# A change to a kernel

A Trainium2 kernel in raw Bass. Each change is traced through the code before it is run; then its result is given, and at the end why.

## The inputs

From the reference program:

~~~python
D_MODEL = 1024
BATCH = 1
SEQ = 512
DEPTH = 2
CHUNK = 64
Q_BLOCK = 128
EPS = 1e-6
NEG_INF = -1e30
MLA_HEADS = 8
QK_NOPE = 64
QK_ROPE = 32
V_HEAD = 64
Q_LORA = 256
KV_LORA = 128
ROPE_THETA = 10000.0
MLA_WIDTH = MLA_HEADS * V_HEAD
POOL_WINDOWS = (2, 4, 8, 16)
POOL_GROUPS = 4
POOL_GROUP_DIM = 64
POOL_WIDTH = POOL_GROUPS * POOL_GROUP_DIM
POOL_MAX_WIN = 16
SGU_BLOCK = 128
SGU_GROUPS = 4
SGU_GROUP_DIM = 64
SGU_WIDTH = SGU_GROUPS * SGU_GROUP_DIM
CONV_K = 3
CONV_WIDTH = 256
N_BRANCH = 4
D_FF = ((8 * D_MODEL + 3 * 256 - 1) // (3 * 256)) * 256
IN_SIZES = (Q_LORA, KV_LORA, QK_ROPE, POOL_WIDTH, SGU_WIDTH, SGU_WIDTH,
            CONV_WIDTH, CONV_WIDTH, CONV_WIDTH, N_BRANCH * D_MODEL)
IN_WIDTH = sum(IN_SIZES)
N_A = DEPTH // 2
N_B = DEPTH - N_A
LEFT_CHUNKS = 8
BAND = (LEFT_CHUNKS + 1) * CHUNK
PAD = LEFT_CHUNKS * CHUNK
D_RNN = D_MODEL
LRU_BLOCKS = 8
LRU_BW = D_RNN // LRU_BLOCKS
CONV_W = 4
LRU_C = 8.0
N_HEADS = 16
HEAD_DIM = D_MODEL // N_HEADS
def setup_inputs(seed=0):
    out = dict(first_inputs(seed))
    for name, value in second_inputs(seed + 1).items():
        if name != "x":
            out[name + "_2"] = value
    return out
def setup_inputs(seed=0):
    import zlib
    import numpy as np
    out = dict(_drawn_inputs(seed))
    spreads = {}
    factors = {'g_cq': 6.738,
     'g_ckv': 4.102,
     'a_norm_2': 4.298,
     'a_conv_b_2': 3.94,
     'a_b_gate_2': 8.0,
     'kv_norm_2': 8.0,
     'k_norm_2': 8.0,
     'b_norm_2': 8.0,
     'b_q_norm_2': 8.0,
     'b_rel_bias_2': 8.0}
    for name, (base, spread) in spreads.items():
        noise = np.random.default_rng([zlib.crc32(name.encode()), seed]).standard_normal(out[name].shape)
        drawn = base * np.exp(spread * noise) if base else spread * noise
        out[name] = __import__('jax').numpy.asarray(drawn.astype(out[name].dtype))
    for name, factor in factors.items():
        out[name] = (out[name] * factor).astype(out[name].dtype)
    return out
~~~

## The kernel

This version passes the check below. Parts that the changes do not touch are left out, as marked.

~~~python
import concourse.bass as bass
from concourse import mybir
from contextlib import ExitStack
F32 = mybir.dt.float32
F32R = mybir.dt.float32r
ALU = mybir.AluOpType
ACT = mybir.ActivationFunctionType
AX = mybir.AxisListType
P = 128
S = 512
D = 1024
DT = D // P
# ... lines 13 to 18 left out
UNIT = 8 * P
WSLOTS = 4
AHEAD = 2
L1 = 2
H1, NOPE, ROPE, VH = 8, 64, 32, 64
QK = NOPE + ROPE
FT = 22
CHUNKS = (8, 8, 6)
U_IN, U_SLOTS, U_YA, U_OUT = 18, 6 * H1 - 1, DT // 2, DT
U_FFN = 2 * FT + DT * len(CHUNKS)
U_LAYER = U_IN + U_SLOTS + U_YA + U_OUT + U_FFN
# ... lines 30 to 39 left out
B2 = L1 * U_LAYER
# ... lines 41 to 46 left out
VCOL, NV = {}, 0
# ... lines 48 to 50 left out
NORMS = {}
# ... lines 52 to 56 left out
    NORMS[_n] = (len(NORMS), _base, _pbase, _t, _pe)
# ... lines 58 to 61 left out
SPLIT, SRC, _at, _src = {}, {}, 0, 0
# ... lines 63 to 67 left out
    SPLIT[_n], SRC[_n] = _at, _src
    _at += _t
    _src += _t * _v
XDONE = {"post_mix0": 0, "post_ffn0": 8, "post_mix1": 16, "post_ffn1": 24, "a_out": 32, "mlp0": 40, "b_out": 48, "mlp1": 56}
def build(nc, xT, w_all, vecs, cossin, win_fix, pool_w, sgu_wT, sgu_b, sgu_g, bias2, outT):
# ... lines 73 to 81 left out
    KB = 1024
    X = at("X", [P, DT, S], F32, room(16 * KB))
    w_hi = at("w_hi", [P, WSLOTS, UNIT], F32R, room(WSLOTS * 4 * KB))
    ow = room(WSLOTS * 4 * KB)
    w_raw = at("w_raw", [P, WSLOTS, UNIT], F32, ow)
    w_lo = at("w_lo", [P, WSLOTS, UNIT], F32R, ow)
    oh = room(32 * KB)
    H_hi = at("H_hi", [P, DT, S], F32R, oh)
    H_lo = at("H_lo", [P, DT, S], F32R, oh + 16 * KB)
# ... lines 91 to 123 left out
    Dn = at("Dn", [P, DT, S], F32, o3)
# ... lines 125 to 134 left out
    ACC = at("ACC", [P, S], F32, og)
    SQ = at("SQ", [P, 2, S], F32, og + 2 * KB)
    G = at("G", [P, 3, S], F32, og)
    XS = at("XS", [P, 2, S], F32, room(4 * KB))
    V = at("V", [P, NV], F32, room(NV * 4))
    CS = at("CS", [P, S], F32, room(2 * KB))
    ident = at("ident", [P, P], F32, room(512))
    ones = at("ones", [P, P], F32, room(512))
# ... lines 143 to 148 left out
    st = at("st", [P, 2, 16], F32, room(128))
# ... lines 150 to 154 left out
    with ctx:
        ps = ctx.enter_context(nc.psum_tensor("ps", [P, 8, S], F32))
        def sem(n):
            return ctx.enter_context(nc.semaphore(n))
        w_loaded = [sem(f"w_loaded{i}") for i in range(WSLOTS)]
        w_hi_ready, w_lo_ready, w_used, unit_out = sem("w_hi_ready"), sem("w_lo_ready"), sem("w_used"), sem("unit_out")
        w_lo_half = sem("w_lo_half")
# ... lines 162 to 165 left out
        x_done = sem("x_done")
        sqp_ready, sq_summed = sem("sqp_ready"), sem("sq_summed")
        g_lin = sem("g_lin")
        gelu_in, cq_root = sem("gelu_in"), sem("cq_root")
        sq_ready, sq_added, ssum_ready, std_ready = sem("sq_ready"), sem("sq_added"), sem("ssum_ready"), sem("std_ready")
        src_ready = sem("src_ready")
        hi_ready = sem("hi_ready")
        lo_ready = sem("lo_ready")
# ... lines 174 to 176 left out
        br_mm, br_act, br_vec = sem("br_mm"), sem("br_act"), sem("br_vec")
        s_ready, max_ready, exp_done, s_free = sem("s_ready"), sem("max_ready"), sem("exp_done"), sem("s_free")
        p_ready, t_done, pt_a, pt_v, pv_done = sem("p_ready"), sem("t_done"), sem("pt_a"), sem("pt_v"), sem("pv_done")
        sig_done = sem("sig_done")
        merged, merged_hi, merged_lo = sem("merged"), sem("merged_hi"), sem("merged_lo")
        f_lin, f_act = sem("f_lin"), sem("f_act")
        lru_act, lru_vec = sem("lru_act"), sem("lru_vec")
        lru_mm, lru_sig, lru_tanh, lru_exp = sem("lru_mm"), sem("lru_sig"), sem("lru_tanh"), sem("lru_exp")
        rec_tap, lru_sq = sem("rec_tap"), sem("lru_sq")
# ... lines 186 to 191 stand in the diff
        bias_loaded = sem("bias_loaded")
        stored = sem("stored")
        def v(name, k=0, n=1):
            return V[:, VCOL[name] + k:VCOL[name] + k + n]
        def f(ap):
            return ap.bitcast(F32)
# ... lines 198 to 207 left out
            t = early[:, u, :] if u < 2 else early2 if u == 2 else probs2[:, u % 4, :]
            return t[:, c:c + n * w[s]]
        def kept_pair(u, s):
            return kept(u, s, 0, 2).rearrange("p (e c) -> p e c", e=2)
# ... lines 212 to 217 stand in the diff
            return ps[:, 4 + k, :] if k < 4 else rec[:, k, :]
        def spare(n):
            return ps[:, 4 + n % 4, :]
        def root_of(n):
            return spare(n) if n >= 4 else lru_t[:, n, :]
        def first_units(l):
            u = l * U_LAYER
            return dict(win=u, slots=u + U_IN, ya=u + U_IN + U_SLOTS, out=u + U_IN + U_SLOTS + U_YA,
                        ffn=u + U_IN + U_SLOTS + U_YA + U_OUT)
# ... lines 227 to 241 left out
        def part(l, h, n):
            return N_PART * l + 1 + S_PARTS[h] + n + 1
# ... lines 244 to 255 left out
        def _(eng):
# ... lines 257 to 273 left out
        def _(eng):
# ... lines 275 to 312 left out
        def _(act):
            def split_weights(u, c):
                if isinstance(u, int) and u >= NU:
                    return
                act.wait_ge(w_loaded[c % WSLOTS], (u - (c % WSLOTS)) * (16 // WSLOTS) + 16)
                nc.scalar.activation(w_hi[:, c % WSLOTS, :], w_raw[:, c % WSLOTS, :], ACT.Copy).then_inc(w_hi_ready, 1)
            def tick(u, c=None):
                split_weights(u + AHEAD, (u if c is None else c) + AHEAD)
            def norm_tile(name, src, ready, k, split, dst):
                n, b, pb, t, on_pe = NORMS[name]
                if ready is x_loaded:
                    act.wait_ge(x_loaded[k], 16)
                else:
# ... lines 326 to 333 stand in the diff
                    act.wait_ge(sq_added, b + k - 1)
                nc.scalar.activation(SQ[:, (b + k) % 2, :], src(k), ACT.Square).then_inc(sq_ready, 1)
                if split:
                    nc.scalar.activation(dst(k), src(k), ACT.Copy, scale=v(name, k)).then_inc(hi_ready, 1)
            def norm(name, src, ready, d, split=None, dst=None, meanwhile=None, by_token=False, after=None):
                n, b, pb, t, on_pe = NORMS[name]
                for k in range(t):
                    norm_tile(name, src, ready, k, split, dst)
                    if after:
                        after(k)
                norm_root(name, d, meanwhile, by_token)
            def norm_root(name, d, meanwhile=None, by_token=False):
                n, b, pb, t, on_pe = NORMS[name]
                if meanwhile:
                    meanwhile()
                act.wait_ge(ssum_ready, n + 1)
                if not on_pe:
                    act.wait_ge(sq_added, b + t)
                if by_token:
# ... lines 353 to 358 stand in the diff
                for k in range(DT):
                    tick(u0 + k)
                    if k:
                        tile(k - 1)
            H_dst = lambda k: H_hi[:, k, :]
            def split_src(name, t, dst, src):
                for k in range(t):
                    act.wait_ge(src_ready, SRC[name] + k + 1)
                    nc.scalar.activation(dst(k), src(k), ACT.Copy).then_inc(hi_ready, 1)
# ... lines 368 to 399 left out
            def gate(l, h, b):
                dst = G[:, b - 1, :] if b else G0[:, h, :]
                act.wait_ge(g_lin, l * 4 * DT + 4 * h + (b or 4))
                nc.scalar.activation(dst, dst, ACT.Sigmoid).then_inc(sig_done, 1)
            def slot(l, h):
# ... lines 405 to 414 left out
                for j in range(4):
                    w = P * (j + 1)
                    i = nc.scalar.activation(probs[:, off:off + w], score(j, 0, w), ACT.Exp, bias=st[:, g % 2, j:j + 1],
                                             scale=QK ** -0.5, accum_out=st[:, g % 2, 4 + j:5 + j])
# ... lines 419 to 439 left out
            def merge_hi(l, m):
                act.wait_ge(merged, l * DT + m + 1)
                nc.scalar.activation(M_hi[:, m, :], XS[:, m % 2, :], ACT.Copy).then_inc(merged_hi, 1)
            act.wait_ge(consts_loaded, 16)
            nc.scalar.activation(hn[:, 0, 0:1], v("eps"), ACT.Copy)
            for l in range(L1):
                U = first_units(l)
                w0 = U["win"]
                def layer_tables():
# ... lines 449 to 459 stand in the diff
                        act.wait_ge(x_loaded[k], 16)
                        nc.scalar.activation(H_hi[:, k, :], X[:, k, :], ACT.Copy, scale=v("pre_mix0", k)).then_inc(hi_ready, 1)
                    split_weights(1, 1)
                    norm("pre_mix0", lambda k: X[:, k, :], x_loaded, D, meanwhile=lambda: (tick(w0 + 1), tick(w0 + 2), layer_tables()),
                         after=lambda k: tick(U["win"]) if k == 3 else None)
                for u in range(w0 + 2 if l else w0 + 3, w0 + 4):
# ... lines 466 to 482 left out
                for t in range(2):
                    for q in range(2):
                        r = slice(64 * q, 64 * q + 64)
                        i = nc.scalar.activation(Y_hi[r, 4 + t, :], ps[r, POOL_BANK[2 * t + q], :], ACT.Copy,
                                                 scale=V[r, VCOL[f"pool_scale{l}"] + t:VCOL[f"pool_scale{l}"] + t + 1])
# ... lines 488 to 498 left out
                for m, u in enumerate((U["ya"], U["ya"] + 1, U["ya"] + 2, None, U["ya"] + 3, None, None, None)):
                    if u is not None:
                        tick(u)
                    merge_hi(l, m)
# ... lines 503 to 518 stand in the diff
                    for j in range(size):
                        e = off + j + l * FT
                        for q in range(2):
                            if 2 * j + q >= ticked:
                                tick(u0 + 2 * j + q if i is None else i * 24 + (u0 + 2 * j + q), u0 + 2 * j + q)
                        e = e if i is None else i * 8 + e
                        act.wait_ge(f_lin, e + 1)
                        nc.scalar.activation(fb[:, j % 2, :], fa[:, j % 2, :], ACT.Silu).then_inc(f_act, 1)
                        act.wait_ge(src_ready, e + (1 + SRC[f"ffn{l}"] - l * FT))
                        nc.scalar.activation(Y_hi[:, j, :], XS[:, j % 2, :], ACT.Copy).then_inc(hi_ready, 1)
                    for m in range(DT):
                        tick(u0 + 2 * size + m if i is None else i * 24 + (u0 + 2 * size + m), u0 + 2 * size + m)
                        if last and m:
                            post_square(f"post_ffn{l}", U["ffn"] + U_FFN - DT, m - 1)
                ffn(8, 0, U["ffn"], 0, 4)
                ffn(8, 0, U["ffn"], 1)
                if l == 0:
                    act.wait_ge(lru_vec, 1)
                    nc.scalar.activation(sp[:, 8:16], sp[:, 0:8], ACT.Exp).then_inc(lru_act, 1)
# ... lines 538 to 547 stand in the diff
            def gates(q):
                if q % 2:
                    act.wait_ge(w_used, U_GATE[q // 2] + 1)
                else:
                    act.wait_ge(lru_mm, q // 2 + 1)
# ... lines 553 to 718 left out
        def _(pe):
            MM = nc.tensor.matmul
            def three(out, wh, wl, xh, xl, start, stop):
                MM(out, wh, xh, start=start, stop=False)
                MM(out, wh, xl, start=False, stop=False)
                return MM(out, wl, xh, start=False, stop=stop)
            def unit(u, c, out, xh, xl, tiles, free, ready=None, squares=None, step=1, made=lo_ready):
                pe.wait_ge(w_lo_ready, u + 1)
                if free is not None:
                    pe.wait_ge(unit_out, free)
                s = c % WSLOTS
                for k in range(tiles):
                    if squares:
                        squares(k)
                    if ready is not None:
# ... lines 734 to 739 stand in the diff
                def product(u, k):
                    s = u % WSLOTS
                    return three(ps[:, s, :], w_hi[:, s, k * P:(k + 1) * P], w_lo[:, s, k * P:(k + 1) * P], xh(k), xl(k), k == 0, k == DT - 1)
                def tile(k):
                    pe.wait_ge(lo_ready, ready + k + 1)
                for k in range(wide):
                    tile(k)
                    for u in range(u0, u0 + n - (1 if k < late else 0)):
                        if late and k == late and u == u0 + n - 1:
                            pe.wait_ge(w_lo_ready, u0 + n)
                            pe.wait_ge(unit_out, u0 + n - 4)
                            for q in range(late):
                                product(u, q)
                        product(u, k)
                    if squares:
                        squares(k)
                for u in range(u0, u0 + n):
                    for k in range(wide, DT):
                        if u == u0:
                            tile(k)
                        m = product(u, k)
                        if u == u0 and squares:
                            squares(k)
                    m.then_inc(w_used, 1)
            Hh, Hl = (lambda k: H_hi[:, k, :]), (lambda k: H_lo[:, k, :])
            Yh, Yl = (lambda k: Y_hi[:, k, :]), (lambda k: Y_lo[:, k, :])
            Mh, Ml = (lambda k: M_hi[:, k, :]), (lambda k: M_lo[:, k, :])
# ... lines 767 to 807 stand in the diff
                    for i in range(j + 1):
                        c0 = col[i] + (j - i) * P
                        m = nc.tensor.transpose(ps[:, at[i], c0:c0 + P], probs_of(j)[:, i * P:(i + 1) * P], ident[:])
                m.then_inc(done, 1)
# ... lines 812 to 933 left out
            def attended(l):
                for q in range(U_YA):
                    u = first_units(l)["ya"] + q
                    pe.wait_ge(w_lo_ready, u + 1)
                    for e in range(2):
                        o = YA0 + 2 * q + e
                        freed(l, o)
                        for k in range(4):
                            if q == 0 and e == 0:
                                pe.wait_ge(lo_ready, SPLIT[f"att{l}"] + k + 1)
                            c0 = (4 * e + k) * P
                            m = three(ps[:, bank(o), :], w_hi[:, u % 4, c0:c0 + P], w_lo[:, u % 4, c0:c0 + P], Y_hi[:, k, :], Y_lo[:, k, :], k == 0, k == 3)
                        m.then_inc(w_used if e else part_mm, 1)
            pe.wait_ge(consts_made, 6)
            for _ in range(20):
                MM(ps[:, 5, 0:P], ones64[:], ident[:], start=True, stop=True)
            pe.wait_ge(consts_made, 12)
            for l in range(L1):
# ... lines 952 to 958 stand in the diff
                    gemm(w0 + 1, 2, Hh, Hl)
                    norm("pre_mix0")
                    gemm(w0 + 3, 2, Hh, Hl)
                norm(f"cq{l}")
                gemm(w0 + 5, 2, Hh, Hl)
                norm(f"ckv{l}")
                gemm(w0 + 7, 3, Hh, Hl)
                pe.wait_ge(unit_out, w0 + 8)
# ... lines 967 to 993 left out
                for i in range(4):
# ... lines 995 to 997 left out
                    MM(o, C_hi[:, 2, t], w_lo[:, u % 4, 0:S], start=False, stop=False)
                    m = MM(o, C_lo[:, 2, t], w_hi[:, u % 4, 0:S], start=False, stop=True)
                m.then_inc(w_used, 1)
                for h in range(H1):
                    slot(l, h)
# ... lines 1003 to 1024 stand in the diff
                if n < 4:
                    pe.wait_ge(unit_out, U_REC[4 + (n - B2) % 4] + 1)
                else:
                    pe.wait_ge(gelu_in, n - 3)
                unit(U_GELU[n], U_GELU[n], ps[:, n % 4, :], Hh, Hl, 8, None)
            def gates(q):
                u = U_GATE[q // 2]
                pe.wait_ge(w_lo_ready, u + 1)
# ... lines 1033 to 1087 left out
            def between(i, at=4):
                def one(k):
                    if k == at:
                        if i % 8 >= 2:
                            head_turn(i - 2)
                        if i % 8:
                            head_sums(i - 1)
                return one
            unit(UK, UK, ps[:, UK % 4, :], Hh, Hl, 8, UK - 3, SPLIT["kv_norm"])
            n, b, pb, t, on_pe = NORMS["kv_norm"]
# ... lines 1098 to 1106 left out
            for half in range(2):
                for q in range(4):
# ... lines 1109 to 1115 left out
                    for k in range(2):
# ... lines 1117 to 1123 left out
                        for i in range(4):
                            t = slice(i * P, (i + 1) * P)
                            first, last = q == 0 and k == 0, q == 3 and k == 1
# ... lines 1127 to 1152 left out
        def _(dve):
            VE = nc.vector
            links = [0]
            def link(ins):
                links[0] += 1
                ins.then_inc(chain, 1)
                dve.wait_ge(chain, links[0])
# ... lines 1160 to 1172 left out
            def add_squares(name, k):
                n, b, pb, t, on_pe = NORMS[name]
                dve.wait_ge(sq_ready, b + k + 1)
                if k == 0:
                    i = VE.tensor_copy(ACC[:], SQ[:, (b + k) % 2, :])
                else:
                    i = VE.tensor_tensor(ACC[:], ACC[:], SQ[:, (b + k) % 2, :], ALU.add)
                i.then_inc(sq_added, 1)
                dve.wait_ge(sq_added, b + k + 1)
            def root(name, dst):
                n, b, pb, t, on_pe = NORMS[name]
                dve.wait_ge(std_ready, n + 1)
                return VE.reciprocal(dst, SQ[:, 0 if on_pe else (b + t) % 2, :])
            def lo_gain(split, k, src, gain, hi, lo):
                dve.wait_ge(hi_ready, SPLIT[split] + k + 1)
                VE.scalar_tensor_tensor(lo, src, gain, f(hi), ALU.mult, ALU.subtract).then_inc(lo_ready, 1)
                dve.wait_ge(lo_ready, SPLIT[split] + k + 1)
            def x_lo(split, gain, k):
                lo_gain(split, k, X[:, k, :], v(gain, k), H_hi[:, k, :], H_lo[:, k, :])
            def norm_x(name, split):
                for k in range(DT):
                    x_lo(split, name, k)
# ... lines 1195 to 1214 stand in the diff
                VE.tensor_tensor(dst, ps[:, u % 4, :], RS[:], ALU.mult).then_inc(unit_out, 1)
                dve.wait_ge(unit_out, u + 1)
            def copy_out(u, dst):
                dve.wait_ge(w_used, u + 1)
                VE.tensor_copy(dst, ps[:, u % 4, :]).then_inc(unit_out, 1)
                dve.wait_ge(unit_out, u + 1)
# ... lines 1221 to 1236 left out
            def inverse(h):
                g = 2 * H1 + h
                dve.wait_ge(exp_done, g + 1)
                if h >= 2:
                    dve.wait_ge(t_done, g - 1)
                VE.reciprocal(st[:, g % 2, 12:16], st[:, g % 2, 4:8]).then_inc(inv_ready, 1)
                dve.wait_ge(inv_ready, h + 1)
# ... lines 1244 to 1292 left out
            def gate(l, h, b):
                u, o = slot_units(l, h)["g"][b], slot_outs(h)["g"][b]
                dst = G[:, b - 1, :] if b else G0[:, h, :]
# ... lines 1296 to 1299 left out
            def conv(l):
# ... lines 1301 to 1368 left out
            for l in range(L1):
                U = first_units(l)
                w0 = U["win"]
# ... lines 1372 to 1449 left out
                dve.wait_ge(w_used, w0 + UV1 + 1)
# ... lines 1451 to 1454 left out
                    slot(l, h)
                attended(l)
                for k in range(U_OUT - 1):
                    copy_out(U["out"] + k, Dn[:, k, :])
# ... lines 1459 to 1467 stand in the diff
                    e_ = (lambda c: c) if i is None else (lambda c: i * 8 + c)
                    for j in range(size):
                        dve.wait_ge(w_used, at_(u0 + 2 * j + 1))
                        VE.tensor_tensor(fa[:, j % 2, :], ps[:, (u0 + 2 * j) % 4, :], RS[:], ALU.mult).then_inc(f_lin, 1)
                        dve.wait_ge(f_lin, e_(l * FT + off + j + 1))
                        dve.sem_inc(unit_out, 1)
                        dve.wait_ge(w_used, at_(u0 + 2 * j + 2))
                        dve.wait_ge(f_act, e_(l * FT + off + j + 1))
                        lk(VE.tensor_tensor(XS[:, j % 2, :], fb[:, j % 2, :], ps[:, (u0 + 2 * j + 1) % 4, :], ALU.mult))
                        dve.sem_inc(unit_out, 1)
                        VE.tensor_tensor(XS[:, j % 2, :], XS[:, j % 2, :], RS[:], ALU.mult).then_inc(src_ready, 1)
                        k0 = SPLIT[f"ffn{l}"] + off + j + 1
                        dve.wait_ge(src_ready, e_(SRC[f"ffn{l}"] + off + j + 1))
# ... lines 1481 to 1487 stand in the diff
                            VE.tensor_copy(Dn[:, m, :], ps[:, c % 4, :]).then_inc(unit_out, 1)
                        else:
                            VE.tensor_tensor(Dn[:, m, :], Dn[:, m, :], ps[:, c % 4, :], ALU.add).then_inc(unit_out, 1)
                        dve.wait_ge(unit_out, at_(c + 1))
# ... lines 1492 to 1498 stand in the diff
                    VE.tensor_scalar(sp[:, 32:40], sp[:, 24:32], 0.0, None, ALU.max).then_inc(lru_vec, 1)
                    dve.wait_ge(lru_vec, 1)
                for i in range(2):
                    ffn(8, U["ffn"], i, 0, link)
                if l == 0:
                    dve.wait_ge(lru_act, 2)
                    link(VE.tensor_tensor(sp[:, 24:32], sp[:, 16:24], sp[:, 32:40], ALU.add))
                    link(VE.tensor_scalar(sp[:, 32:40], sp[:, 24:32], 8.0, None, ALU.mult))
# ... lines 1507 to 1513 stand in the diff
                dve.wait_ge(unit_out, U_REC[k] + 1)
                if k == 6:
                    dve.sem_inc(unit_out, 1)
            def conv(k):
                dve.wait_ge(rec_tap, k + 1)
                for j in (2, 1):
                    link(VE.scalar_tensor_tensor(tapped(k), recp[:, k, j:j + S], v("a_conv", 8 * j + k), tapped(k), ALU.mult, ALU.add))
                VE.scalar_tensor_tensor(rec[:, k, :], recp[:, k, 0:S], v("a_conv", k), tapped(k), ALU.mult, ALU.add).then_inc(src_ready, 1)
# ... lines 1522 to 1544 left out
            def product(n):
                dve.wait_ge(gelu_done, n + 1)
                VE.tensor_tensor(spare(n), lru_t[:, n, :], gelu_g[:, n, :], ALU.mult).then_inc(src_ready, 1)
                dve.wait_ge(src_ready, SRC["lru"] + n + 1)
                if n:
                    lru_lo(n - 1)
# ... lines 1551 to 1718 left out
def lay_out(inp):
# ... lines 1720 to 1728 left out
        at = 0
# ... lines 1730 to 1762 left out
        for size in CHUNKS:
# ... lines 1764 to 1818 left out
    for half in range(2):
        for t in range(2):
            win = (2, 4, 8, 16)[2 * t + half]
# ... lines 1822 to 1841 left out
~~~

## The check

Each version is built for the chip and then run in the instruction-level simulator with its race detector on. The run must end, and the outputs must be finite and agree with the reference within bounds. A version can fail by a data race, a semaphore race, a deadlock, NaN or inf, wrong values, a read of memory that it has not written, or a refusal by the build. The simulator fills memory that was never written with NaN and refuses most reads of bytes that still belong to an earlier tile.

## Change 1, to the kernel above

~~~diff
--- before.py
+++ after.py
@@ -186,6 +186,9 @@
         lru_sum, lru_root, gelu_done = sem("lru_sum"), sem("lru_root"), sem("gelu_done")
         eps_ready = sem("eps_ready")
         post_inv, post_turned = sem("post_inv"), sem("post_turned")
+        half_mm, half_dn, half_sq, half_acc, half_sum, half_std = (
+            sem("half_mm"), sem("half_dn"), sem("half_sq"), sem("half_acc"), sem("half_sum"), sem("half_std"))
+        half_x, half_hi, half_lo, half_sqp = sem("half_x"), sem("half_hi"), sem("half_lo"), sem("half_sqp")
         hn_sq, hn_mm, hn_mean, hn_root, hn_inv, hn_row, hn_turned, hn_done = (
             sem("hn_sq"), sem("hn_mm"), sem("hn_mean"), sem("hn_root"), sem("hn_inv"), sem("hn_row"), sem("hn_turned"), sem("hn_done"))
         inv_ready, scaled_done = sem("inv_ready"), sem("scaled_done")
@@ -212,6 +215,8 @@
         def of_tiles(t, m, u):
             y = t[:, m, :].rearrange("p (q c) -> p q c", c=P)
             return y[:, 0:4:3, :] if u % 2 == 0 else y[:, 1:3, :]
+        def cols2(c):
+            return slice(256 * c, 256 * c + 256)
         def scaled2(u):
             return XS[:, u % 2, 0:2 * P].rearrange("p (q c) -> p q c", c=P)
         def tapped(k):
@@ -326,8 +331,7 @@
                     act.wait_ge(ready[0], ready[1] + k + 1)
                 if on_pe:
                     nc.scalar.activation(dst(k), src(k), ACT.Copy, scale=v(name, k)).then_inc(hi_ready, 1)
-                    if k >= 2:
-                        act.wait_ge(sq_summed, pb // 8 * 7 + k - 1)
+                    act.wait_ge(sq_summed, pb // 8 * 11 + k + 3)
                     nc.scalar.activation(SQ[:, k % 2, :], src(k), ACT.Square).then_inc(sqp_ready, 1)
                     return
                 if b + k >= 2:
@@ -353,6 +357,25 @@
                     nc.scalar.activation(st[:, 1, 8:12], ps[:, 7, 0:4], ACT.Sqrt, bias=v("eps"), scale=1.0 / d).then_inc(std_ready, 1)
                     return
                 nc.scalar.activation(SQ[:, 0 if on_pe else (b + t) % 2, :], ps[:, 7, :], ACT.Sqrt, bias=v("eps"), scale=1.0 / d).then_inc(std_ready, 1)
+            def norm_halves(p, name, then, between):
+                pb = NORMS[then][2]
+                for c in range(2):
+                    for k in range(4):
+                        if c:
+                            act.wait_ge(x_done, XDONE[name] + k + 1)
+                        else:
+                            act.wait_ge(half_x, 4 * p + k + 1)
+                        nc.scalar.activation(H_hi[:, k, cols2(c)], X[:, k, cols2(c)], ACT.Copy, scale=v(then, k)).then_inc(hi_ready if c else half_hi, 1)
+                        if k >= 2:
+                            act.wait_ge(sq_summed, 11 * p + 4 * c + k - 1)
+                        nc.scalar.activation(SQ[:, k % 2, cols2(c)], X[:, k, cols2(c)], ACT.Square).then_inc(sqp_ready if c else half_sqp, 1)
+                        if c == 0 and k == 0:
+                            act.wait_ge(ssum_ready, NORMS[name][0] + 1)
+                            nc.scalar.activation(st[:, 1, 10:12], ps[:, 6, 0:2], ACT.Sqrt, bias=v("eps"), scale=1.0 / D).then_inc(std_ready, 1)
+                between()
+                for k in range(4, DT):
+                    norm_tile(then, lambda k: X[:, k, :], (x_done, XDONE[name]), k, True, H_dst)
+                norm_root(then, D)
             def x_tile(name, done):
                 return lambda k: norm_tile(name, lambda k: X[:, k, :], (x_done, XDONE[done]), k, True, H_dst)
             def tick_and_split(u0, tile):
@@ -449,11 +472,12 @@
                     for dst, src in ((poolw, pool_w), (sguw, sgu_wT), (sgub, sgu_b), (sgug, sgu_g)):
                         act.dma_start(dst[:], src[l]).then_inc(layer_loaded, 16)
                 if l:
-                    act.wait_ge(w_used, U["win"])
-                    act.wait_ge(lo_ready, SPLIT[f"conv{l - 1}"] + 2)
-                    layer_tables()
-                    norm(f"pre_mix{l}", lambda k: X[:, k, :], (x_done, XDONE[f"post_ffn{l - 1}"]), D, True, H_dst,
-                         after=lambda k: tick(U["win"] + 1) if k == 3 else None)
+                    def tables_and_tick():
+                        act.wait_ge(w_used, U["win"])
+                        act.wait_ge(lo_ready, SPLIT[f"conv{l - 1}"] + 2)
+                        layer_tables()
+                        tick(U["win"] + 1)
+                    norm_halves(2 * l - 1, f"post_ffn{l - 1}", f"pre_mix{l}", tables_and_tick)
                 else:
                     split_weights(0, 0)
                     for k in range(DT):
@@ -503,16 +527,24 @@
                 tick(U["out"])
                 def post_square(name, u0, k):
                     norm_tile(name, lambda k: Dn[:, k, :], (unit_out, u0), k, None, None)
-                def post_root(name):
+                def last_tile(p, name, srcs, readies):
+                    n, b, pb, t, on_pe = NORMS[name]
+                    s = (b + DT - 1) % 2
                     nc.scalar.activation(hn[:, 0, 0:1], ones[:, 0:1], ACT.Sqrt)
-                    norm_root(name, D, by_token=True)
+                    act.wait_ge(sq_added, b + DT - 2)
+                    act.wait_ge(*readies[0])
+                    nc.scalar.activation(SQ[:, s, cols2(0)], srcs[0], ACT.Square).then_inc(half_sq, 1)
+                    act.wait_ge(half_sum, p + 1)
+                    nc.scalar.activation(st[:, 1, 8:10], ps[:, 7, 0:2], ACT.Sqrt, bias=v("eps"), scale=1.0 / D).then_inc(half_std, 1)
+                    tick(U["ffn"] if p % 2 == 0 else (l + 1) * U_LAYER)
+                    act.wait_ge(*readies[1])
+                    nc.scalar.activation(SQ[:, s, cols2(1)], srcs[1], ACT.Square).then_inc(sq_ready, 1)
                 for k in range(1, U_OUT):
                     tick(U["out"] + k)
                     post_square(f"post_mix{l}", U["out"], k - 1)
-                norm_tile(f"post_mix{l}", lambda k: ps[:, (U["out"] + k) % 4, :], (w_used, U["out"]), DT - 1, None, None)
-                post_root(f"post_mix{l}")
-                tick(U["ffn"])
-                norm(f"pre_ffn{l}", lambda k: X[:, k, :], (x_done, XDONE[f"post_mix{l}"]), D, True, H_dst, after=lambda k: tick(U["ffn"] + 1) if k == 3 else None)
+                ul = U["out"] + DT - 1
+                last_tile(2 * l, f"post_mix{l}", (ps[:, ul % 4, cols2(0)], ps[:, 6, cols2(1)]), ((half_mm, 2 * l + 1), (w_used, ul + 1)))
+                norm_halves(2 * l, f"post_mix{l}", f"pre_ffn{l}", lambda: tick(U["ffn"] + 1))
                 tick(U["ffn"] + 2)
                 tick(U["ffn"] + 3)
                 def ffn(size, off, u0, i, ticked=0, last=False):
@@ -538,10 +570,9 @@
                     act.wait_ge(lru_act, 1)
                     nc.scalar.activation(sp[:, 16:24], sp[:, 8:16], ACT.Ln, bias=1.0).then_inc(lru_act, 1)
                 ffn(6, 16, U["ffn"] + 48, None, 0, True)
-                post_square(f"post_ffn{l}", U["ffn"] + U_FFN - DT, DT - 1)
-                post_root(f"post_ffn{l}")
-                tick((l + 1) * U_LAYER)
-            norm("a_norm", lambda k: X[:, k, :], (x_done, XDONE["post_ffn1"]), D, True, H_dst, after=lambda k: tick(B2 + 1) if k == 3 else None)
+                ul = U["ffn"] + U_FFN - 1
+                last_tile(2 * l + 1, f"post_ffn{l}", (Dn[:, DT - 1, cols2(0)], Dn[:, DT - 1, cols2(1)]), ((half_dn, l + 1), (unit_out, ul + 1)))
+            norm_halves(2 * L1 - 1, f"post_ffn{L1 - 1}", "a_norm", lambda: tick(B2 + 1))
             def rec_hi(k):
                 act.wait_ge(src_ready, SRC["rec"] + k + 1)
                 nc.scalar.activation(Y_hi[:, k, :], rec[:, k, :], ACT.Copy).then_inc(hi_ready, 1)
@@ -734,6 +765,73 @@
                         pe.wait_ge(made, ready + (step * (k + 1)))
                     m = three(out, w_hi[:, s, k * P:(k + 1) * P], w_lo[:, s, k * P:(k + 1) * P], xh(k), xl(k), k == 0, k == tiles - 1)
                 m.then_inc(w_used, 1)
+            def together_halves(p, u0, split):
+                pb = NORMS[split][2]
+                def product(u, k, c=None):
+                    s, cs = u % WSLOTS, slice(0, S) if c is None else cols2(c)
+                    return three(ps[:, s, cs], w_hi[:, s, k * P:(k + 1) * P], w_lo[:, s, k * P:(k + 1) * P], H_hi[:, k, cs], H_lo[:, k, cs], k == 0, k == DT - 1)
+                def squares(k):
+                    pe.wait_ge(sqp_ready, pb + k + 1)
+                    MM(ps[:, 7, :], ones[:], SQ[:, k % 2, :], start=False, stop=k == DT - 1).then_inc(sq_summed if k < DT - 1 else ssum_ready, 1)
+                pe.wait_ge(w_lo_ready, u0 + 2)
+                pe.wait_ge(unit_out, u0 - 1)
+                pe.wait_ge(half_std, p + 1)
+                for c in range(2):
+                    for k in range(4):
+                        if c:
+                            pe.wait_ge(lo_ready, SPLIT[split] + k + 1)
+                        else:
+                            pe.wait_ge(half_lo, 4 * p + k + 1)
+                        for u in range(u0, u0 + 3):
+                            if c == 0 and k == 0 and u == u0 + 2:
+                                pe.wait_ge(w_lo_half, u + 1)
+                            product(u, k, c)
+                        if c:
+                            pe.wait_ge(sqp_ready, pb + k + 1)
+                        else:
+                            pe.wait_ge(half_sqp, 4 * p + k + 1)
+                        MM(ps[:, 7, cols2(c)], ones[:], SQ[:, k % 2, cols2(c)], start=k == 0, stop=False).then_inc(sq_summed, 1)
+                        if c == 0 and k == 1:
+                            inverse_row(p, 1)
+                pe.wait_ge(w_lo_ready, u0 + 3)
+                pe.wait_ge(lo_ready, SPLIT[split] + 5)
+                for u in range(u0, u0 + 3):
+                    product(u, 4)
+                squares(4)
+                for u in range(u0, u0 + 3):
+                    for k in range(5, DT):
+                        if u == u0:
+                            pe.wait_ge(lo_ready, SPLIT[split] + k + 1)
+                        m = product(u, k)
+                        if u == u0:
+                            squares(k)
+                    m.then_inc(w_used, 1)
+            def inverse_row(p, c):
+                pe.wait_ge(post_inv, 2 * p + c + 1)
+                for j in range(2):
+                    m = MM(ps[:, 4 + 2 * c, j * P:(j + 1) * P], st[:, 0, 8 + 2 * c + j:9 + 2 * c + j].to_broadcast([P, P]), ident[:], start=True, stop=True)
+                m.then_inc(post_turned, 1)
+            def last_unit(p, name, u, xh, xl, tiles, at):
+                n, b, pb, t, on_pe = NORMS[name]
+                pe.wait_ge(w_lo_ready, u + 1)
+                pe.wait_ge(unit_out, u - 3)
+                s = u % WSLOTS
+                for c in range(2):
+                    for k in range(tiles):
+                        if c and k == at:
+                            pe.wait_ge(half_acc, p + 1)
+                            pe.wait_ge(std_ready, n)
+                            for j in range(2):
+                                m = MM(ps[:, 7, j:j + 1], ACC[:, j * P:(j + 1) * P], ones[:, 0:1], start=True, stop=True)
+                            m.then_inc(half_sum, 1)
+                        m = three(ps[:, 6 if c else s, cols2(c)], w_hi[:, s, k * P:(k + 1) * P], w_lo[:, s, k * P:(k + 1) * P],
+                                  xh(k)[:, cols2(c)], xl(k)[:, cols2(c)], k == 0, k == tiles - 1)
+                    m.then_inc(w_used if c else half_mm, 1)
+                inverse_row(p, 0)
+                pe.wait_ge(sq_added, b + t)
+                for j in range(2):
+                    m = MM(ps[:, 6, j:j + 1], ACC[:, (2 + j) * P:(3 + j) * P], ones[:, 0:1], start=True, stop=True)
+                m.then_inc(ssum_ready, 1)
             def together(u0, n, xh, xl, ready, squares, wide=5, late=0):
                 pe.wait_ge(w_lo_ready, u0 + n - (1 if late else 0))
                 pe.wait_ge(unit_out, u0 + n - 4 - (1 if late else 0))
@@ -767,41 +865,12 @@
             def gemm(u0, n, xh, xl, tiles=8):
                 for u in range(u0, u0 + n):
                     unit(u, u, ps[:, u % 4, :], xh, xl, tiles, u - 3 if u >= 4 else None)
-            def square_sum(name):
-                n, b, pb, t, on_pe = NORMS[name]
-                def one(k):
-                    if k == 0:
-                        pe.wait_ge(std_ready, n)
-                    pe.wait_ge(sqp_ready, pb + k + 1)
-                    MM(ps[:, 7, :], ones[:], SQ[:, k % 2, :], start=k == 0, stop=k == t - 1).then_inc(sq_summed if k < t - 1 else ssum_ready, 1)
-                return one
             def norm(name):
                 n, b, pb, t, on_pe = NORMS[name]
-                if on_pe:
-                    for k in range(t):
-                        square_sum(name)(k)
-                    return
                 pe.wait_ge(sq_added, b + t)
                 if n:
                     pe.wait_ge(std_ready, n)
                 MM(ps[:, 7, :], ones[:], ACC[:], start=True, stop=True).then_inc(ssum_ready, 1)
-            def keep_awake(n):
-                for _ in range(n):
-                    MM(ps[:, 5, 0:2 * P], ones[:], CS[:, 0:2 * P], start=True, stop=True)
-            def post_norm(p, name):
-                n, b, pb, t, on_pe = NORMS[name]
-                keep_awake(2 if name.startswith("post_mix") else 5)
-                pe.wait_ge(sq_added, b + t)
-                pe.wait_ge(std_ready, n)
-                for j in range(4):
-                    m = MM(ps[:, 7, j:j + 1], ACC[:, j * P:(j + 1) * P], ones[:, 0:1], start=True, stop=True)
-                m.then_inc(ssum_ready, 1)
-                keep_awake(2)
-                pe.wait_ge(post_inv, p + 1)
-                for j in range(4):
-                    m = MM(ps[:, 6, j * P:(j + 1) * P], st[:, 0, 8 + j:9 + j].to_broadcast([P, P]), ident[:], start=True, stop=True)
-                m.then_inc(post_turned, 1)
-                keep_awake(6)
             def turn(probs_of, at, done):
                 col = [0, 0, 0, 256]
                 for j in range(4):
@@ -952,7 +1021,7 @@
                 U = first_units(l)
                 w0 = U["win"]
                 if l:
-                    together(w0, 3, Hh, Hl, SPLIT[f"pre_mix{l}"], square_sum(f"pre_mix{l}"))
+                    together_halves(2 * l - 1, w0, f"pre_mix{l}")
                     gemm(w0 + 3, 2, Hh, Hl)
                 else:
                     unit(w0, w0, ps[:, w0 % 4, :], Hh, Hl, 8, None, SPLIT[f"pre_mix{l}"])
@@ -1003,22 +1072,22 @@
                 attended(l)
                 uo = U["out"]
                 unit(uo, uo, ps[:, uo % 4, :], Mh, Ml, 8, uo - 3, DT * l, made=merged_lo)
-                gemm(uo + 1, U_OUT - 1, Mh, Ml)
-                post_norm(2 * l, f"post_mix{l}")
-                together(U["ffn"], 3, Hh, Hl, SPLIT[f"pre_ffn{l}"], square_sum(f"pre_ffn{l}"))
-                def ffn(size, u0, i, e, first=0):
+                gemm(uo + 1, U_OUT - 2, Mh, Ml)
+                last_unit(2 * l, f"post_mix{l}", uo + U_OUT - 1, Mh, Ml, DT, 4)
+                together_halves(2 * l, U["ffn"], f"pre_ffn{l}")
+                def ffn(size, u0, i, e, first=0, downs=DT):
                     for j in range(first, 2 * size):
                         u = u0 + j if i is None else i * 24 + (u0 + j)
                         unit(u, u0 + j, ps[:, (u0 + j) % 4, :], Hh, Hl, 8, u - 3)
-                    for m in range(8):
+                    for m in range(downs):
                         c = u0 + 2 * size + m
                         u = c if i is None else i * 24 + c
                         unit(u, c, ps[:, c % 4, :], Yh, Yl, size, u - 3, (e if i is None else i * 8 + e) if m == 0 else None)
                 ffn(8, U["ffn"], 0, SPLIT[f"ffn{l}"], 3)
                 ffn(8, U["ffn"], 1, SPLIT[f"ffn{l}"])
-                ffn(6, U["ffn"] + 48, None, SPLIT[f"ffn{l}"] + 16)
-                post_norm(2 * l + 1, f"post_ffn{l}")
-            together(B2, 3, Hh, Hl, SPLIT["a_norm"], square_sum("a_norm"))
+                ffn(6, U["ffn"] + 48, None, SPLIT[f"ffn{l}"] + 16, downs=DT - 1)
+                last_unit(2 * l + 1, f"post_ffn{l}", U["ffn"] + U_FFN - 1, Yh, Yl, 6, 5)
+            together_halves(2 * L1 - 1, B2, "a_norm")
             def rec_unit(k):
                 unit(U_REC[k], U_REC[k], ps[:, (B2 + k) % 4, :], Hh, Hl, 8, B2 + k - 3)
             def gelu_unit(n):
@@ -1195,20 +1264,77 @@
                 for k in range(DT):
                     add_squares(name, k)
                 link(root(name, RS[:]))
-            def post_norm(p, name, then, split):
-                dve.wait_ge(std_ready, NORMS[name][0] + 1)
-                VE.reciprocal(st[:, 0, 8:12], st[:, 1, 8:12]).then_inc(post_inv, 1)
-                dve.wait_ge(post_inv, p + 1)
-                dve.wait_ge(post_turned, p + 1)
-                def part(k):
-                    link(VE.scalar_tensor_tensor(XS[:, k % 2, :], Dn[:, k, :], v(name, k), ps[:, 6, :], ALU.mult, ALU.mult))
-                part(0)
-                for k in range(DT):
+            def post_norm(p, name, then, u, added):
+                n, b, pb, t, on_pe = NORMS[name]
+                s, d = (b + DT - 1) % 2, DT - 1
+                def last_half(c, bank_):
+                    src, dst = ps[:, bank_, cols2(c)], Dn[:, d, cols2(c)]
+                    return VE.tensor_tensor(dst, dst, src, ALU.add) if added else VE.tensor_copy(dst, src)
+                def add_half(c):
+                    return VE.tensor_tensor(ACC[:, cols2(c)], ACC[:, cols2(c)], SQ[:, s, cols2(c)], ALU.add)
+                def inverse(c):
+                    VE.reciprocal(st[:, 0, 8 + 2 * c:10 + 2 * c], st[:, 1, 8 + 2 * c:10 + 2 * c]).then_inc(post_inv, 1)
+                    dve.wait_ge(post_inv, 2 * p + c + 1)
+                def part(k, c):
+                    link(VE.scalar_tensor_tensor(XS[:, k % 2, cols2(c)], Dn[:, k, cols2(c)], v(name, k), ps[:, 4 + 2 * c, 0:256], ALU.mult, ALU.mult))
+                def part_of(k):
+                    two = lambda ap: ap.rearrange("p (c n) -> p c n", c=2)
+                    link(VE.scalar_tensor_tensor(two(XS[:, k % 2, :]), two(Dn[:, k, :]), v(name, k), ps[:, 4:7:2, 0:256], ALU.mult, ALU.mult))
+                def add_half_x(k, c):
+                    VE.tensor_tensor(X[:, k, cols2(c)], X[:, k, cols2(c)], XS[:, k % 2, cols2(c)], ALU.add).then_inc(x_done if c else half_x, 1)
+                    dve.wait_ge(x_done if c else half_x, XDONE[name] + k + 1 if c else 4 * p + k + 1)
+                def lo_half(k, c):
+                    dve.wait_ge(hi_ready if c else half_hi, SPLIT[then] + k + 1 if c else 4 * p + k + 1)
+                    VE.scalar_tensor_tensor(H_lo[:, k, cols2(c)], X[:, k, cols2(c)], v(then, k), f(H_hi[:, k, cols2(c)]), ALU.mult,
+                                            ALU.subtract).then_inc(lo_ready if c else half_lo, 1)
+                    dve.wait_ge(lo_ready if c else half_lo, SPLIT[then] + k + 1 if c else 4 * p + k + 1)
+                dve.wait_ge(half_mm, p + 1)
+                if added:
+                    last_half(0, u % 4).then_inc(half_dn, 1)
+                    dve.wait_ge(half_dn, p // 2 + 1)
+                dve.wait_ge(half_sq, p + 1)
+                add_half(0).then_inc(half_acc, 1)
+                dve.wait_ge(half_acc, p + 1)
+                if not added:
+                    link(last_half(0, u % 4))
+                dve.wait_ge(half_std, p + 1)
+                inverse(0)
+                dve.wait_ge(w_used, u + 1)
+                last_half(1, 6).then_inc(unit_out, 1)
+                dve.wait_ge(unit_out, u + 1)
+                dve.wait_ge(post_turned, 2 * p + 1)
+                part(0, 0)
+                add_half_x(0, 0)
+                dve.wait_ge(sq_ready, b + DT)
+                add_half(1).then_inc(sq_added, 1)
+                dve.wait_ge(sq_added, b + DT)
+                part(1, 0)
+                lo_half(0, 0)
+                add_half_x(1, 0)
+                dve.wait_ge(std_ready, n + 1)
+                inverse(1)
+                part(2, 0)
+                lo_half(1, 0)
+                add_half_x(2, 0)
+                part(3, 0)
+                lo_half(2, 0)
+                add_half_x(3, 0)
+                dve.wait_ge(post_turned, 2 * p + 2)
+                part(0, 1)
+                lo_half(3, 0)
+                for k in range(4):
+                    add_half_x(k, 1)
+                    if k < 3:
+                        part(k + 1, 1)
+                    else:
+                        part_of(4)
+                    lo_half(k, 1)
+                for k in range(4, DT):
                     VE.tensor_tensor(X[:, k, :], X[:, k, :], XS[:, k % 2, :], ALU.add).then_inc(x_done, 1)
                     dve.wait_ge(x_done, XDONE[name] + k + 1)
                     if k + 1 < DT:
-                        part(k + 1)
-                    x_lo(split, then, k)
+                        part_of(k + 1)
+                    x_lo(then, then, k)
                 link(root(then, RS[:]))
             def scaled_out(u, dst):
                 dve.wait_ge(w_used, u + 1)
@@ -1459,9 +1585,7 @@
                     if k:
                         add_squares(f"post_mix{l}", k - 1)
                 add_squares(f"post_mix{l}", DT - 2)
-                add_squares(f"post_mix{l}", DT - 1)
-                copy_out(U["out"] + DT - 1, Dn[:, DT - 1, :])
-                post_norm(2 * l, f"post_mix{l}", f"pre_ffn{l}", f"pre_ffn{l}")
+                post_norm(2 * l, f"post_mix{l}", f"pre_ffn{l}", U["out"] + DT - 1, False)
                 def ffn(size, u0, i, off, lk, last=False):
                     st_ = 24
                     at_ = (lambda c: c) if i is None else (lambda c: i * st_ + c)
@@ -1481,7 +1605,7 @@
                         dve.wait_ge(hi_ready, e_(k0))
                         VE.tensor_tensor(Y_lo[:, j, :], XS[:, j % 2, :], f(Y_hi[:, j, :]), ALU.subtract).then_inc(lo_ready, 1)
                         dve.wait_ge(lo_ready, e_(k0))
-                    for m in range(8):
+                    for m in range(DT - 1 if last else DT):
                         c = u0 + 2 * size + m
                         dve.wait_ge(w_used, at_(c + 1))
                         if i == 0:
@@ -1492,7 +1616,7 @@
                         if last and m:
                             add_squares(f"post_ffn{l}", m - 1)
                     if last:
-                        add_squares(f"post_ffn{l}", DT - 1)
+                        add_squares(f"post_ffn{l}", DT - 2)
                 if l == 0:
                     link(VE.tensor_scalar(sp[:, 24:32], v("a_lam", 0, 8), -1.0, None, ALU.mult))
                     link(VE.tensor_tensor(sp[:, 0:8], sp[:, 24:32], v("a_lam", 0, 8), ALU.min))
@@ -1507,7 +1631,7 @@
                     VE.tensor_scalar(sp[:, 24:32], sp[:, 32:40], -1.0, None, ALU.mult).then_inc(lru_vec, 1)
                     dve.wait_ge(lru_vec, 2)
                 ffn(6, U["ffn"] + 48, None, 16, link, True)
-                post_norm(2 * l + 1, f"post_ffn{l}", *(("a_norm", "a_norm") if l == L1 - 1 else (f"pre_mix{l + 1}", f"pre_mix{l + 1}")))
+                post_norm(2 * l + 1, f"post_ffn{l}", "a_norm" if l == L1 - 1 else f"pre_mix{l + 1}", U["ffn"] + U_FFN - 1, True)
             def rec_out(k):
                 dve.wait_ge(w_used, U_REC[k] + 1)
                 VE.tensor_tensor(recp[:, k, 3:515], ps[:, (B2 + k) % 4, :], RS[:], ALU.mult).then_inc(unit_out, 1)
~~~

### Trace

1. Hunks in diff order.
 - New semaphores `half_*`, and `cols2(c)`, columns 256c to 256c+255.
 - `norm_tile`: the wait becomes `sq_summed >= pb // 8 * 11 + k + 3`.
 - ACT `norm_halves`: X, H_hi and SQ by column halves for tiles 0-3; reads bank 6 columns 0-1 into `st[:, 1, 10:12]`.
 - ACT layer start, `last_tile`, and the `norm_halves` calls replace `norm` and `post_root`; bank 7 columns 0-1 are read, and for post_mix bank 6 columns 256-511.
 - PE `together_halves`, `inverse_row`, `last_unit`: banks u%4, 4, 6 and 7.
 - PE removes `square_sum`, `keep_awake` and `post_norm`; its call sites change.
 - DVE `post_norm` is rewritten by halves; its callers drop the last copy and the last `add_squares`.

2. Square counters. In one phase `together_halves` increments `sq_summed` 4 + 4 times for the half tiles, then in `squares(4)`, `squares(5)`, `squares(6)`: 11. `squares(7)` increments `ssum_ready`. In `norm_tile` with pb=0, k=4 waits for 7, which is the read of c=1, k=2, the last reader of SQ slot 0. k=7 waits for 10, the read of tile 5 in slot 1. In `norm_halves`, c=1, k=2 waits for 5, the read of c=1, k=0. With pb=8, p=1, both bases are 11. The counts agree.

3. Could the three engines block each other at the second half of the post norm? ACT at c=0, k=0 issues half_hi and half_sqp, then waits `ssum_ready`. PE gives it after `sq_added >= b + t`. DVE gives that after `part(0, 0)`, `add_half_x(0, 0)` and the wait on `sq_ready`. `part(0, 0)` needs `post_turned` 2p+1, from `inverse_row(p, 0)`, which needs `inverse(0)`, which needs `half_std`. ACT issues that before its second square. DVE `lo_half(0, 0)` needs half_hi 4p+1, already issued by ACT before its `ssum_ready` wait. PE's `inverse_row(p, 1)` stands after c=0, k=1 and needs `half_lo` 4p+2; DVE runs `lo_half(1, 0)` after `inverse(1)` and before its wait on `post_turned` 2p+2. No cycle appears in the printed lines.

4. The banks of the last unit. Half 0 goes to bank u%4, half 1 to bank 6, so DVE and ACT may read half 0 while PE writes half 1. For half 0 of post_mix, DVE waits `half_sq` before `link(last_half(0, u % 4))`, so the ACT read is over. For half 1, ACT waits `w_used, ul + 1` and reads `ps[:, 6, cols2(1)]`; DVE waits `w_used, u + 1` and runs `last_half(1, 6)`. Nothing orders the two reads, since DVE waits `sq_ready, b + DT` only afterwards. The Trainium skill's PSUM page counts a ScalarE read against a VectorE read of one bank and quadrant as a collision. On values both are reads and neither alters data; whether the detector objects to a pair of reads is not settled by the printed lines. This stays a possible fault for `post_mix0` and `post_mix1`. For post_ffn ACT squares Dn instead, so the pair does not arise.

5. Other bank 6 and bank 7 order. PE writes bank 6 columns 0-1 after `sq_added >= b + t`, which follows both the ACT square and the DVE copy. `inverse_row(p, 1)` rewrites bank 6 after `post_inv` 2p+2, which follows ACT's Sqrt read through `std_ready`. Bank 7 is written in `together_halves` after `half_std`, hence after the ACT read. DVE reads bank 4 in `part(k, 0)` and bank 6 in `part(k, 1)`, each after `post_turned`. These close.

6. Free banks for the three units of `together_halves`. With u0 = U["ffn"], `unit_out >= u0 - 1` covers unit u0-2, the former user of bank (u0+2)%4. The last unit u0-1 uses (u0-1)%4, untouched by u0, u0+1, u0+2. This holds too.

7. Accumulation flags in `together_halves`. The loop is `for c in range(2)` outside, `for k in range(4)` inside, and the product is `three(ps[:, s, cs], ..., k == 0, k == DT - 1)`. Run for unit u0, bank s:
 - c=0, k=0: start=True on columns 0-255; the bank's bits are cleared, then set for 0-255.
 - c=0, k=1..3: start=False, columns 0-255 accumulate tiles 0-3.
 - c=1, k=0: start=True on columns 256-511 of the same bank s.
 - c=1, k=1..3: columns 256-511 accumulate.
 - `product(u, 4)`: c is None, columns 0-511, start=False; then 5, 6, 7.
 Question: do columns 0-255 keep their bits through c=1, k=0? The Trainium skill's PSUM page says that a matmul with `first_mm` clears the bits over the whole 2 KiB bank on the quadrants written, whichever columns it writes, leaving the data. A bank is 512 fp32, so both halves are one zero region, and all 128 partitions are written. The bits of columns 0-255 are therefore clear when `product(u, 4)` arrives.

8. Consequence. The first matmul of `product(u, 4)` overwrites columns 0-255, its other two add, and tiles 5, 6, 7 add. Columns 0-255 end with tiles 4-7 only; columns 256-511 have all eight. The 12 matmuls of tiles 0-3 are lost for tokens 0-255 in units u0, u0+1 and u0+2.

9. The same in bank 7: `MM(ps[:, 7, cols2(c)], ..., start=k == 0, stop=False)`. At c=1, k=0 the flag clears the bits of columns 0-255, and `squares(4)` with start=False over 512 columns overwrites them. The square sum of tokens 0-255 holds four of eight tiles, so the root is too small by about sqrt(2), and RS too large, for every use of this norm.

10. Does a line close this? No zeroing of the banks, no start tied to c, and no separate bank for c=1 is printed in `together_halves`. `last_unit` does use bank 6 for its second half, but `together_halves` keeps both halves in bank s. PE writes complete in issue order, so the result does not depend on timing. The calls are for pre_ffn0, pre_mix1, pre_ffn1 and a_norm, all on the path to the output. The values stay finite: bits were set or data overwritten by real products, and the partial sums of squares are positive.

11. Weighing. The lost partial sums occur on every schedule, with large errors in half of the tokens. The unordered pair of reads of bank 6 (step 4) is possible as an earlier report, but no data depends on it. No deadlock or count error turned up. The forecast is finite but wrong outputs.

Verdict before the run: it gives wrong values (chance of passing: 12 in 100).

### Result

The version failed with a data race.

~~~text
PsumBankConflict: PSUM bank conflict (core 0): Activation READ(ps) and the earlier DVE READ(ps) both use PSUM bank 6, partitions 0-31, and nothing orders them: the earlier instruction is DVE instruction #329 and engine Activation is only synchronized with DVE instructions through #326.
Prior Instruction I-16262 : DVE TensorCopy wait:S[w_used]>=77 out=[dt.float32@Dn_84_set+3840:[[4096, 128], [1, 256]]] in=[dt.float32@ps_set+3328:[[4096, 128], [1, 256]]]  update:S[unit_out]++1
Current Instruction I-769 : ACT Activation wait:S[w_used]>=77 out=[dt.float32@SQ_95_set+256:[[1024, 128], [1, 256]]] in=[dt.float32@ps_set+3328:[[4096, 128], [1, 256]], 0, 1, 0] func=ActivationFunctionType.Square  update:S[sq_ready]++1
~~~

## Trying a fix

Step 4 found this: DVE's TensorCopy `last_half(1, 6)` and ACT's Square read bank 6 after `w_used` 77, unordered. ACT should wait for the copy's `unit_out`. The separate fault of steps 7 to 9 is mended too: one start per bank.

~~~diff
--- before.py
+++ after.py
@@ -544,5 +544,5 @@
                     post_square(f"post_mix{l}", U["out"], k - 1)
                 ul = U["out"] + DT - 1
-                last_tile(2 * l, f"post_mix{l}", (ps[:, ul % 4, cols2(0)], ps[:, 6, cols2(1)]), ((half_mm, 2 * l + 1), (w_used, ul + 1)))
+                last_tile(2 * l, f"post_mix{l}", (ps[:, ul % 4, cols2(0)], ps[:, 6, cols2(1)]), ((half_mm, 2 * l + 1), (unit_out, ul + 1)))
                 norm_halves(2 * l, f"post_mix{l}", f"pre_ffn{l}", lambda: tick(U["ffn"] + 1))
                 tick(U["ffn"] + 2)
@@ -770,5 +770,5 @@
                 def product(u, k, c=None):
                     s, cs = u % WSLOTS, slice(0, S) if c is None else cols2(c)
-                    return three(ps[:, s, cs], w_hi[:, s, k * P:(k + 1) * P], w_lo[:, s, k * P:(k + 1) * P], H_hi[:, k, cs], H_lo[:, k, cs], k == 0, k == DT - 1)
+                    return three(ps[:, s, cs], w_hi[:, s, k * P:(k + 1) * P], w_lo[:, s, k * P:(k + 1) * P], H_hi[:, k, cs], H_lo[:, k, cs], k == 0 and c == 0, k == DT - 1)
                 def squares(k):
                     pe.wait_ge(sqp_ready, pb + k + 1)
@@ -791,5 +791,5 @@
                         else:
                             pe.wait_ge(half_sqp, 4 * p + k + 1)
-                        MM(ps[:, 7, cols2(c)], ones[:], SQ[:, k % 2, cols2(c)], start=k == 0, stop=False).then_inc(sq_summed, 1)
+                        MM(ps[:, 7, cols2(c)], ones[:], SQ[:, k % 2, cols2(c)], start=k == 0 and c == 0, stop=False).then_inc(sq_summed, 1)
                         if c == 0 and k == 1:
                             inverse_row(p, 1)
~~~

The copy's own increment now orders ACT's read of bank 6 after DVE's; DVE reaches it without the second square, so no cycle arises. The start at c == 0 clears the whole bank, so the first write at c == 1 overwrites and the first half keeps its bits. This relies on the checker clearing by bank; by written columns only, the second half would add stale data. A hidden race elsewhere also remains possible. Chance of passing: 66 in 100.

The patched version passed the check.

The pass shows that the detector finds nothing unordered on bank 6 in that run and that the outputs agree; the patched version was not run on a chip. It cures the fault: ACT's second square waits for DVE's copy. The overlap that it removes is the fault itself: the two reads of one bank and quadrant must stand in some order. The two start hunks were not tested alone, so neither is proven. For post_mix DVE could instead wait for `sq_ready` before `last_half(1, 6)`; that order was not run.

## Why change 1 failed

The deciding rule is the race detector's: two engines that use one bank and quadrant with nothing ordering them conflict, reads against reads included; by the Trainium skill's PSUM page two engines there at once collide. By that page a chip raises `PSUM_COLLISION` and colliding readers mostly get wrong data, so a chip is exposed too if the reads overlap (not run). Before the change `add_squares(f"post_mix{l}", DT - 1)` stood before `copy_out`, so DVE waited for ACT's square before it read the bank.

The trace in hindsight. Step 4 found the exact pair and quoted the rule, then left it open: "whether the detector objects to a pair of reads is not settled by the printed lines". The check fails a version by a data race, and the message shows that a pair of reads counts. Step 4 reasoned that "neither alters data" and step 11 ranked by "no data depends on it"; the stored bytes are safe, but by the PSUM page the values that the colliding readers get are not. The pair is met at `post_mix0`, during the run; wrong values are judged only at the end.

Steps 7-9 gave a second fault, from the start flags. By the skill's zero-region rule it holds, and the patched version changes those two flags; no run showed its effect alone. With `k == 0 and c == 0`, the full-width products still get start=False, because k is at least 4 there.

To carry over. When a change lets two engines read one PSUM bank in the same quadrant of partitions, check that one read waits for the other, not merely that both wait for the producer; an unordered read pair is itself a fault and is reported before wrong values.
